# A change to a kernel

A Trainium2 kernel in raw Bass. Each change is traced through the code before it is run; then its result is given, and at the end why.

## The inputs

From the reference program:

~~~python
D_MODEL = 1024
BATCH = 1
SEQ = 256
DEPTH = 2
N_MIXERS = 4
F32 = jnp.float32
ROPE_THETA = 10000.0
DEEPNORM_ALPHA = (2.0 * DEPTH) ** 0.25
DEEPNORM_BETA = (8.0 * DEPTH) ** -0.25
LN_EPS = 1e-5
NEG_INF = -1e30
D_FF = ((8 * D_MODEL + 3 * 256 - 1) // (3 * 256)) * 256
RWKV_HEAD_DIM = 64
RWKV_HEADS = D_MODEL // RWKV_HEAD_DIM
RWKV_LORA_DECAY = 64
RWKV_LORA_ICLR = 64
RWKV_LORA_GATE = 128
RWKV_GN_EPS = 64e-5
GDN_HEAD_DIM = 128
GDN_HEADS = D_MODEL // GDN_HEAD_DIM
GDN_CONV = 4
GDN_CHUNK = 64
GDN_QKV = 3 * GDN_HEADS * GDN_HEAD_DIM
GDN_PROJ = 4 * GDN_HEADS * GDN_HEAD_DIM + 2 * GDN_HEADS
DIFF_HEADS = 8
DIFF_HEAD_DIM = D_MODEL // (2 * DIFF_HEADS)
ATTN_Q_BLOCK = 128
SWA_HEAD_DIM = 64
SWA_Q_HEADS = D_MODEL // SWA_HEAD_DIM
SWA_KV_HEADS = SWA_Q_HEADS // 8
SWA_WINDOW = 128
SWA_QKV = (SWA_Q_HEADS + 2 * SWA_KV_HEADS) * SWA_HEAD_DIM
N_META = 16
BLOCK = 128
SSD_HEADS = 8
SSD_HEAD_DIM = 64
SSD_D = SSD_HEADS * SSD_HEAD_DIM
SSD_GROUPS = 2
SSD_STATE = 64
def setup_inputs(seed=0):
    out = dict(first_inputs(seed))
    for name, value in second_inputs(seed + 1).items():
        if name != "x":
            out[name + "_2"] = value
    return out
def setup_inputs(seed=0):
    import zlib
    import numpy as np
    out = dict(_drawn_inputs(seed))
    spreads = {}
    factors = {'rwkv_w1': 8.0,
     'rwkv_w2': 8.0,
     'rwkv_a0': 5.752,
     'rwkv_k_k': 4.178,
     'rwkv_gn_g': 8.0,
     'rwkv_gn_b': 8.0,
     'gdn_norm_g': 8.0,
     'conv_b_2': 6.205,
     'd_skip_2': 8.0,
     'ssd_norm_g_2': 7.804,
     'fox_f_b_2': 27.984,
     'mla_q_norm_g_2': 8.0,
     'mla_kv_norm_g_2': 8.0}
    for name, (base, spread) in spreads.items():
        noise = np.random.default_rng([zlib.crc32(name.encode()), seed]).standard_normal(out[name].shape)
        drawn = base * np.exp(spread * noise) if base else spread * noise
        out[name] = jnp.asarray(drawn.astype(out[name].dtype))
    for name, factor in factors.items():
        out[name] = (out[name] * factor).astype(out[name].dtype)
    return out
~~~

## The kernel

This version passes the check below. Parts that the changes do not touch are left out, as marked.

~~~python
from contextlib import ExitStack
import numpy as np
import concourse.bass as bass
from concourse import mybir
ALU = mybir.AluOpType
ACT = mybir.ActivationFunctionType
F32 = mybir.dt.float32
F32R = mybir.dt.float32r
AX_X = mybir.AxisListType.X
P = 128
D = 1024
DT = D // P
SEQ = 256
META = 16
TALL = META + SEQ
# ... lines 16 to 18 left out
FT = FF // P
BLOCKS = 16
RING = 5
HIGHS = 3
SLOTS = 10
EPS_LN = 1e-5
# ... lines 25 to 30 stand in the diff
PIECE_SLABS = 4
ADA_SLABS = len(PIECES) * PIECE_SLABS
PROJ_SLABS = 14
def _dense(name, layer, n_tiles, k_tiles):
    return [(name, layer, n, k) for n in range(n_tiles) for k in range(k_tiles)]
def _first_four(tiles, k_tiles):
# ... lines 37 to 90 left out
STAGE_AT = [sum(STAGE_SLABS[x] for x in STAGES[:n]) for n in range(len(STAGES) + 1)]
HIGH_SLOT = {"ffn": 5, "gdn": 7, "mixer": 8}
BETA_AT = [8 * k if k < 4 else 32 + 8 * k for k in range(8)]
def _beta_and_decay(ba):
    full = np.zeros((P, P), np.float32)
    for k, at in enumerate(BETA_AT):
# ... lines 97 to 102 left out
    cols, at = {}, 0
    def add(name, n):
        nonlocal at
        cols[name] = at
        at += n
# ... lines 108 to 133 left out
def constants():
    parts, cols, at = [], {}, 0
    def add(name, a):
        nonlocal at
        a = np.asarray(a, np.float32)
        full = np.zeros((P, a.shape[1]), np.float32)
        full[: a.shape[0]] = a
        cols[name] = at
        at += a.shape[1]
        parts.append(full)
    i = np.arange(P)
    r, c = i[:, None], i[None, :]
    add("ident", r == c)
    add("ones", np.ones((P, P)))
# ... lines 148 to 154 stand in the diff
    add("mean", np.full((P, P), 1.0 / D))
    add("half_mean", np.full((P, P), 2.0 / D))
    add("sign12", np.where(np.arange(12) < 8, 1.0, -1.0)[:, None])
    add("hsel8", np.concatenate([np.repeat(np.arange(8)[None, :] == j, P, 0) for j in range(8)], 1))
    add("reset64", np.broadcast_to((np.arange(SEQ) % 64 != 0)[None, :], (P, SEQ)))
    add("half", np.stack([i < 64, i >= 64], 1))
# ... lines 161 to 165 left out
    add("sel12", np.concatenate([np.repeat(np.arange(12)[:, None] == h, P, 1) for h in range(12)], 1))
    freq = (10000.0 ** (-np.arange(0, 32, 2, dtype=np.float32) / 32)).astype(np.float32)
    ang = (freq[i % 16][:, None] * np.arange(TALL, dtype=np.float32)[None, :]).astype(np.float32)
# ... lines 169 to 178 left out
    add("later64", NEG * (s64 > t64))
    add("less_head_mean", (r == c) - (r // 64 == c // 64) / 64.0)
    cols["_all"] = at
    return cols, np.concatenate(parts, 1)
def stage_tokens(n):
    return SEQ if n < 3 or n == len(STAGES) - 1 else TALL
def after_mixer(l):
    return SEQ if l == DEPTH - 1 else TALL
class Counts:
    def __init__(self):
        self.sent, self.taken, self.last = {}, {}, None
    def sig(self, sem):
        self.sent[sem] = self.sent.get(sem, 0) + 1
        self.last = (sem, self.sent[sem])
        return sem
# ... lines 194 to 196 left out
def first_and_second_block(nc, stream, ada, params, consts, xin, cin, meta, out):
# ... lines 198 to 201 left out
    CC, _ = constants()
    nv, na, ng = nc.vector, nc.scalar, nc.gpsimd
    with ExitStack() as ctx:
# ... lines 205 to 211 left out
        tile_bytes = 4 * TALL
        ctx.enter_context(nc.sbuf_tensor("large", [P, (arena_at - ring_at) // 4 + SLOTS * DT * TALL], F32))
# ... lines 214 to 219 left out
        arena = over("arena", [P, SLOTS, DT, TALL], F32, arena_at)
        arena_parts = over("arena_parts", [P, SLOTS, DT, TALL], F32R, arena_at)
        input_parts = {n: arena_parts[:, slot_] for n, slot_ in (("low", 1), *HIGH_SLOT.items())}
        hidden_parts = {n: over(f"hidden_{n}", [P, FT, TALL], F32R, arena_at + slot_ * DT * tile_bytes)
                        for n, slot_ in (("high", 2), ("low", 6))}
        par = sb("par", [P, PC["_n"]])
        con = sb("con", [P, CC["_n"]])
        cond = sb("cond", [P, DT])
        one = sb("one", [P, 1])
# ... lines 229 to 232 left out
        small = sb("small", [P, 3, TALL])
        silu_t = sb("silu_t", [P, 2, TALL])
        XX = sb("XX", [P, 4, 2, P])
# ... lines 236 to 241 left out
        prob_even = sb("prob_even", [P, 3, TALL])[:, :, :]
        masks = prob_even.rearrange("p a t -> p (a t)")[:, 0:CC["_all"] - CC["_n"]]
        WL = sb("WL", [P, DT, 4])[:, :, :]
        bank = [ctx.enter_context(nc.psum_tensor(f"bank{b}", [P, 512], F32)) for b in range(BANKS)]
# ... lines 246 to 297 left out
        logits_masked, probs_ready, probs_turned = sem("logits_masked"), sem("probabilities_ready"), sem("probabilities_turned")
        value_ready, delta_state = sem("new_values_ready"), sem("delta_state_ready")
        XAS, US = 0, 1
        def x_sums(half, T):
            return acc[:, 0, TALL * half:TALL * half + T]
# ... lines 303 to 306 left out
        def tl(i, j, T=SEQ, t0=0):
# ... lines 308 to 310 left out
        def cm(name, w=P, off=0, rows=P, r0=0):
            return con[r0:rows, CC[name] + off:CC[name] + off + w]
        ident = cm("ident")
        def input_high(stage, k, T):
            return input_parts[stage][:, k, TALL - T:TALL]
        def input_rest(k, T):
            return input_parts["low"][:, k, TALL - T:TALL]
        def input_both(stage, k):
            return arena_parts[:, 1:HIGH_SLOT[stage] + 1:HIGH_SLOT[stage] - 1, k, META:TALL]
# ... lines 320 to 322 left out
            return hidden_parts["high"][:, f, 0:T]
        def hidden_rest(f, T):
            return hidden_parts["low"][:, f, 0:T]
        PK = (0, TALL, TALL + TALL - P)
        flat = lambda s, a, b: arena[:, s].rearrange("p j t -> p (j t)")[:, a:b]
        XD = flat(6, 0, 1536).rearrange("p (n f) -> p n f", n=3)
# ... lines 329 to 335 stand in the diff
        def least(h, i, rows):
# ... lines 337 to 343 stand in the diff
            return masks[:, CC[name] - CC["_n"]:CC[name] - CC["_n"] + w]
        GRAM = flat(3, 0, 2048).rearrange("p (g e c s f) -> p g e c s f", g=2, e=2, c=2, s=2)
        XR = XX.rearrange("p a b f -> p (a b f)").rearrange("p (g e c x f) -> p g e c x f", g=2, e=2, c=2, x=2)
        ZR = ZZ.rearrange("p a f -> p (a f)").rearrange("p (g u f) -> p g u f", g=2, u=4)
        late = con[:, CC["_late"]:CC["_n"]]
        CONDS = silu_t.rearrange("p a t -> p (a t)")[:, 0:32 * DT].rearrange("p (k m) -> p k m", k=DT)
# ... lines 350 to 368 left out
        KEYS = (XX[:, 0:2].rearrange("p n c f -> p n (c f)"), XX[:, 2:4].rearrange("p n c f -> p n (c f)"),
                ZZ.rearrange("p (n c) f -> p n (c f)", n=2), AZ.rearrange("p n c f -> p n (c f)"))
        FIRST_KEYS = XX.rearrange("p n c f -> p n (c f)")
# ... lines 372 to 380 left out
        def xview(T):
            return TALL - T
# ... lines 383 to 385 left out
        def _(sp):
# ... lines 387 to 396 left out
            sp.dma_start(ident, consts[:, 0:P]).then_inc(ident_loaded, 16)
            for a in range(HIGHS):
                ada_slab(a)
            for dst, src in ((par[:, :], params), (arena[:, XAS, :, META:TALL], xin), (arena[:, US, :, 0:META], meta)):
# ... lines 401 to 404 left out
            sp.dma_start(con[:, P:CC["_late"]], consts[:, P:CC["_late"]]).then_inc(consts_loaded, 16)
            sp.dma_start(masks, consts[:, CC["_n"]:CC["_all"]]).then_inc(masks_loaded, 16)
# ... lines 407 to 415 left out
            sp.dma_start(late, consts[:, CC["_late"]:CC["_n"]]).then_inc(late_loaded, 16)
            for s in range(PROJ_SLABS + RING, slabs):
                slab(s)
            for half in range(2):
                js = slice(4 * half, 4 * half + 4)
                sp.wait_ge(output_ready, 4 * half + 4)
                sp.dma_start(out[:, js], arena[:, US, js, META:TALL]).then_inc(stored, 16)
            sp.wait_ge(stored, 32)
        @block.tensor
        def _(eng):
# ... lines 426 to 429 left out
                r = prev[b] or "vector"
                n = pe.nth(free[r][b], 1 if prev[b] else 0)
                prev[b] = None
                return free[r][b], n
            def mm(o, l, r, start=True, stop_=True, hold=False):
                ins = nc.tensor.matmul(o, l, r, start=start, stop=stop_, skip_group_check=True)
# ... lines 436 to 443 stand in the diff
            def closing(b, reader):
                prev[b] = reader
                return full[reader][b]
            def told(b, reader):
                return full[reader][b]
# ... lines 449 to 451 left out
            def w(key):
# ... lines 453 to 455 left out
                assert M[n] == key, (M[n], key)
# ... lines 457 to 462 left out
            def split_block(key):
# ... lines 464 to 466 left out
                assert M[n] == key, (M[n], key)
# ... lines 468 to 484 left out
            def split_product(o, key, x_high, x_low, first, last, signal=None):
                w_high, w_low = split_block(key)
                by_parts(o, w_high, w_low, x_high, x_low, first, last, signal)
            def first_four(stage, tiles, T, signals):
                for b in range(4):
                    eng.wait_ge(*freed(b))
                for k in range(DT):
# ... lines 492 to 494 left out
                    for b, (w_high, w_low) in enumerate(blocks):
# ... lines 496 to 498 left out
                    for b, (w_high, w_low) in enumerate(blocks):
# ... lines 500 to 529 left out
            def shift(T):
                for b in (1, 2, 3):
                    eng.wait_ge(*freed(b))
                mm(bank[3][:, 0:T], cm("half_mean"), x_sums(0, T), True, True, hold=True).then_inc(told(3, "vector"), 1)
# ... lines 534 to 555 left out
            def norm(T):
# ... lines 557 to 561 left out
                mm(bank[4][:, 0:T], cm("mean"), tl(XAS, 7, T, t0), False, True, hold=True).then_inc(told(4, "vector"), 1)
                eng.wait_ge(squared, pe.nth(squared, 8))
                mm(bank[5][:, 0:T], cm("mean"), tl(9, 7, T), False, True, hold=True).then_inc(told(5, "vector"), 1)
# ... lines 565 to 604 left out
            def row_sums(src_slot, b, reader, sel, width, wait=None):
                eng.wait_ge(*freed(b))
                for j in range(DT):
                    m = mm(bank[b][0:width, 0:SEQ], cm(sel, width, width * j), tl(src_slot, j), j == 0,
                           j == 7, hold=j == 7)
                    if j == 7:
                        m.then_inc(told(b, reader), 1)
# ... lines 612 to 670 left out
            for k in range(8):
# ... lines 672 to 674 left out
                if k == 7:
                    m.then_inc(told(4, "scalar"), 1)
            owed.append(lerp_used)
            eng.wait_ge(lerp_ready, pe.nth(lerp_ready, 8))
            for k in range(8):
                wk = ring[:, ((at[0] - 8 + k) // BLOCKS) % RING, (at[0] - 8 + k) % BLOCKS, :]
                m = mm(bank[5][64:128, 0:SEQ], wk[:, 64:128], L[0](k), k == 0, k == 7, hold=k == 7)
                if k == 7:
                    m.then_inc(told(5, "scalar"), 1)
# ... lines 684 to 749 left out
            def turn_unit(g):
                eng.wait_ge(unit_ready[g], pe.nth(unit_ready[g]))
                for u in range(4):
                    for cc in range(2):
# ... lines 754 to 757 left out
                        if last:
                            m.then_inc(told(g, "scalar"), 1)
            def middle(g, l):
# ... lines 761 to 764 left out
                for u in range(4):
                    for cc in range(2):
# ... lines 767 to 770 left out
                        if last:
                            m.then_inc(told(g, "vector"), 1)
            def merged(g, l):
# ... lines 774 to 777 left out
                for u in range(4):
# ... lines 779 to 782 left out
                    for cc in range(2):
# ... lines 784 to 787 left out
                        if last:
                            m.then_inc(told(b, "vector"), 1)
            def solve_sides(g):
                for tau in range(2):
                    b = FACTOR_BANKS[g][tau]
                    eng.wait_ge(*freed(b))
                    for e in range(2):
                        for cc in range(2):
# ... lines 796 to 799 left out
                            if last:
                                m.then_inc(told(b, "scalar"), 1)
            def solve(g):
                for tau in range(2):
                    b = FACTOR_BANKS[g][tau]
                    eng.wait_ge(sides_ready, pe.nth(sides_ready))
                    for e in range(2):
                        for cc in range(2):
# ... lines 808 to 811 left out
                            if last:
                                m.then_inc(told(b, "scalar"), 1)
# ... lines 814 to 881 left out
            def less_mean(q):
# ... lines 883 to 885 left out
                m.then_inc(told(q, "scalar"), 1)
# ... lines 887 to 912 left out
            for j in range(DT):
# ... lines 914 to 917 left out
                for c in (1, 2, 3):
                    for e in range(2):
# ... lines 920 to 923 left out
                        if last:
                            m.then_inc(told(b, "vector"), 1)
# ... lines 926 to 954 left out
            def gate_rows():
                eng.wait_ge(a2p, pe.nth(a2p))
                for n, (row, c) in enumerate(((0, 0), (0, 1), (4, 0), (4, 1), (5, 0), (5, 1))):
                    m = transpose_to(bank[4][:, 8 * n:8 * n + 8], arena[0:8, 9, row, P * c:P * c + P], rows=8,
                                     hold=n == 5)
                    if n == 5:
                        m.then_inc(told(4, "vector"), 1)
# ... lines 962 to 985 left out
            for p in range(2):
# ... lines 987 to 989 left out
                for hb in range(4):
                    for cc in range(2):
# ... lines 992 to 994 left out
                        if last:
                            m.then_inc(told(4, "scalar"), 1)
                for g in range(2):
                    for u in range(4):
                        h, tau = 4 * p + 2 * g + u // 2, u % 2
                        for cc in range(2):
# ... lines 1001 to 1004 left out
                            if last:
                                m.then_inc(told(2 + g, "vector"), 1)
# ... lines 1007 to 1013 left out
                for hb in range(4):
# ... lines 1015 to 1017 left out
                    if hb % 2:
                        m.then_inc(told(b, "scalar"), 1)
# ... lines 1020 to 1035 left out
                for g in range(2):
                    b = 4 + g
                    for u in range(4):
                        for cc in range(2):
# ... lines 1040 to 1042 left out
                            if last:
                                m.then_inc(told(b, "vector"), 1)
                for g in range(2):
                    for u in range(4):
                        for cc in range(2):
# ... lines 1048 to 1050 left out
                            if last:
                                m.then_inc(told(6 + cc, "scalar"), 1)
                for c in range(4):
                    tau, cc = c // 2, c % 2
                    rows, ts = half_rows(cc), slice(64 * c, 64 * c + 64)
                    if c:
# ... lines 1057 to 1059 left out
                        for hb in range(4):
                            m = mm(bank[0][rows, P * hb:P * hb + P], DKEY[:, cc, hb, tau], DSTATE[:, hb], True, True,
                                   hold=hb == 3)
                            if hb == 3:
                                m.then_inc(told(0, "vector"), 1)
# ... lines 1065 to 1071 left out
                    if c < 3:
                        for hb in range(4):
                            m = mm(bank[2][:, P * hb:P * hb + P], DTOK[rows, 2, hb, tau], DNEW[rows, hb, tau], True, True,
                                   hold=hb == 3)
                            if hb == 3:
                                m.then_inc(told(2, "vector"), 1)
# ... lines 1078 to 1082 left out
                    if p and c in (1, 2):
                        eng.wait_ge(head_squared, pe.nth(head_squared))
                        pair_sums(US, c - 1, 5 + c, META)
            for q in (2, 3):
                eng.wait_ge(head_squared, pe.nth(head_squared))
                pair_sums(US, q, 2 + q, META)
# ... lines 1089 to 1092 left out
            T = TALL
            UA = lambda k: tl(US, k, T)
            QT = ((0, 128), (128, 128), (256, 16))
            def by_packed(o, lhs, rhs, hold):
                for i, (s0, sn) in enumerate(QT):
                    m = mm(o[:, s0:T], lhs(i, sn), rhs[0:sn, PK[i]:PK[i] + T - s0], i == 0, i == 2, hold=hold and i == 2)
                return m
            def mixer(l):
                first_four("mixer", [("mix_in", l, n) for n in range(4)], T, [told(b, "vector") for b in B4])
# ... lines 1102 to 1104 left out
                for k in range(8):
                    c = slice(12 * k, 12 * k + 12)
                    by_parts(bank[4][0:12, 0:T], w_high[:, c], w_low[:, c], input_high("mixer", k, T),
                             input_rest(k, T), k == 0, k == 7, told(4, "scalar"))
# ... lines 1109 to 1115 left out
                for k in range(2):
                    m = mm(bank[4][:, 0:T], cm("ones"), tl(6, k, T), k == 0, k == 1, hold=k)
                    if k:
                        m.then_inc(told(4, "vector"), 1)
                mm(bank[5][:, 0:T], cm("ones"), tl(6, 2, T), True, True, hold=True).then_inc(told(5, "vector"), 1)
# ... lines 1121 to 1128 left out
                for i, (s0, sn) in enumerate(QT):
                    for n, row in enumerate((4, 5)):
                        o = 24 * i + 12 * n
                        m = transpose_to(bank[6][0:sn, o:o + 12], arena[0:12, 9, row, s0:s0 + sn], rows=12,
                                         hold=i == 2 and n)
                        if i == 2 and n:
                            m.then_inc(told(6, "vector"), 1)
                eng.wait_ge(a2p, pe.nth(a2p))
                eng.wait_ge(v2p, pe.nth(v2p))
                for i, (s0, sn) in enumerate(QT):
                    b = (2, 3, 6)[i]
                    eng.wait_ge(*freed(b))
                    for j in range(4):
                        m = transpose_to(bank[b][0:sn, P * j:P * j + P], tl(2, j, T)[:, s0:s0 + sn], hold=j == 3)
                        if j == 3:
                            m.then_inc(closing(b, "vector"), 1)
                for i, (s0, sn) in enumerate(QT):
                    b = (7, 0, 1)[i]
                    eng.wait_ge(*freed(b))
                    for n, (s, j) in enumerate(((4, 2), (4, 3), (5, 2), (5, 3))):
                        m = transpose_to(bank[b][0:sn, P * n:P * n + P], tl(s, j, T)[:, s0:s0 + sn], hold=n == 3)
                        if n == 3:
                            m.then_inc(closing(b, "scalar"), 1)
                for g in range(2):
                    for i, (s0, sn) in enumerate(QT):
# ... lines 1154 to 1156 left out
                        m = mm(bank[b][0:sn, o:o + T - s0], tl(8, 4 + g, T)[:, s0:s0 + sn],
                               tl(2, 5, T)[:, s0:T], True, True, hold=i != 1)
                        if i != 1:
                            m.then_inc(closing(b, "vector"), 1)
                def running_sum(h):
# ... lines 1162 to 1166 left out
                    mm(bank[b][:, 0:T], cm("sel12", P, P * h), arena[:, 9, 5, 0:T], True, True,
                       hold=True).then_inc(told(b, "vector"), 1)
                def state_space(j):
# ... lines 1170 to 1172 left out
                    eng.wait_ge(decayed, pe.nth(decayed))
                    for i, (s0, sn) in enumerate(QT):
                        for e in range(2):
                            h, last = 2 * j + e, i == 2 and e
                            m = mm(bank[b][64 * e:64 * e + 64, s0:T], XD[0:sn, i, 64 * h:64 * h + 64],
                                   EE[0:sn, h, PK[i]:PK[i] + T - s0], i == 0, i == 2, hold=last)
# ... lines 1179 to 1185 stand in the diff
                            h, rows = 2 * p + e, half_rows(e)
                            mm(to(e), tl(7, h, T)[rows, q0:kn], tl(4 if h < 4 else 5, h % 4 // 2, T)[rows, 0:kn], True, False)
                        for e in range(2):
                            h = 2 * p + e
                            if h < 4:
                                m = mm(to(e), cm("sel12", qn, P * (8 + h)), arena[:, 9, 6, 0:kn], False, True, hold=i)
                            else:
                                m = mm(to(e), tl(8, h - 4, T)[:, q0:kn], tl(4, 7, T)[:, 0:kn], False, True, hold=i)
                            if i:
                                m.then_inc(told(2 * e + i // 2, "vector"), 1)
# ... lines 1196 to 1218 stand in the diff
                    running_sum(h)
                for b in range(4):
                    eng.wait_ge(*freed(b))
                logits(0)
                running_sum(4)
# ... lines 1224 to 1236 left out
                for p in range(4):
                    for e in range(2):
                        turned(2 * p + e)
                    if p == 1:
                        eng.wait_ge(a2p, pe.nth(a2p))
                        for g, b in enumerate(SSD_SUM_BANKS):
# ... lines 1243 to 1278 left out
        def _(eng):
# ... lines 1280 to 1303 left out
            def weights_high(q):
# ... lines 1305 to 1308 left out
                act(high[:, q % HIGHS], ring[:, s % RING], ACT.Copy).then_inc(a.sig(high_ready), 1)
            def scaled(a_slab):
                at = a_slab % HIGHS
                eng.wait_ge(ada_loaded[at], 16 * (a_slab // HIGHS + 1))
                for half in range(2):
# ... lines 1314 to 1318 left out
                    act(to, ada_ring[:, at, half], ACT.Copy, scale=cond[:, k:k + 1]).then_inc(a.sig(ada_scaled), 1)
            def piece_rows(n):
# ... lines 1321 to 1323 left out
                act(acc[:, n % 2, 0:512], bank[6][:, :], ACT.Copy).then_inc(a.sig(rows_ready), 1)
# ... lines 1325 to 1341 left out
            def ffn(n, T):
                q0 = STAGE_AT[n]
                weights_high(q0 + 2)
                weights_high(q0 + 3)
                for f in range(FT):
                    eng.wait_ge(gate_full, a.nth(gate_full))
                    two_halves = f >= 2 and T == SEQ
                    if two_halves:
                        act(HALF[:, 0], bank[2 * (f % 3)][:, 0:T], ACT.Copy).then_inc(a.sig(half_out), 1)
# ... lines 1351 to 1355 left out
                    if two_halves:
                        eng.wait_ge(up_full, full_up)
                        act(HALF[:, 1], bank[2 * (f % 3) + 1][:, 0:T], ACT.Copy).then_inc(a.sig(half_out), 1)
# ... lines 1359 to 1382 left out
            act(small[64:128, 0, 0:SEQ], bank[5][64:128, 0:SEQ], ACT.Copy).then_inc(a.sig(a2p), 1)
# ... lines 1384 to 1403 left out
            for n in range(8):
                b = B4[n % 4]
                eng.wait_ge(full_for_scalar[b], a.nth(full_for_scalar[b]))
                act(tl(7, n), bank[b][:, 0:SEQ], ACT.Copy).then_inc(a.sig(free["scalar"][b]), 1)
# ... lines 1408 to 1415 left out
            for n in range(8):
                b = B4[n % 4]
                eng.wait_ge(full_for_scalar[b], a.nth(full_for_scalar[b]))
                act(tl(8, n), bank[b][:, 0:SEQ], ACT.Copy).then_inc(a.sig(free["scalar"][b]), 1)
# ... lines 1420 to 1425 left out
            act(small[0:16, 1, 0:SEQ], bank[5][0:16, 0:SEQ], ACT.Copy).then_inc(a.sig(a2p), 1)
# ... lines 1427 to 1438 left out
            for i in range(DT // 2):
                for g in range(2):
                    for tau in range(2):
                        b = 4 + tau
                        eng.wait_ge(full_for_scalar[b], a.nth(full_for_scalar[b]))
                        act(TOKENS[g][:, tau], bank[b][:, 0:384].rearrange("p (n f) -> p n f", n=3), ACT.Copy).then_inc(a.sig(astep), 1)
                        act(SIDES[g][:, tau, :, 0:64], bank[b][:, 384:512].rearrange("p (n f) -> p n f", n=2), ACT.Copy).then_inc(a.sig(free["scalar"][b]), 1)
                for g in range(2):
                    eng.wait_ge(full_for_scalar[g], a.nth(full_for_scalar[g]))
                    act(XR[:, g, :, :, 0], bank[g][:, 0:256].rearrange("p (e c f) -> p e c f", e=2, c=2), ACT.Copy).then_inc(a.sig(turned_ready[g]), 1)
# ... lines 1449 to 1451 left out
                for g in range(2):
                    for tau in range(2):
                        b = FACTOR_BANKS[g][tau]
                        eng.wait_ge(full_for_scalar[b], a.nth(full_for_scalar[b]))
                        act(SIDES[g][:, tau, :, 64:P], bank[b][:, 0:P].rearrange("p (n f) -> p n f", n=2), ACT.Copy).then_inc(a.sig(sides_ready), 1)
                for g in range(2):
                    for tau in range(2):
                        b = FACTOR_BANKS[g][tau]
                        eng.wait_ge(full_for_scalar[b], a.nth(full_for_scalar[b]))
                        act(SOLVED[g][:, tau], bank[b][:, 0:256].rearrange("p (n f) -> p n f", n=2), ACT.Copy).then_inc(a.sig(solved_ready), 1)
                for g in range(2):
                    for cc in (1, 0):
# ... lines 1464 to 1466 left out
                        act(halves(5), bank[b][:, 0:256].rearrange("p (c q f) -> p c q f", c=2, q=2)[:, :, 1], ACT.Copy).then_inc(a.sig(astep), 1)
                        if cc:
                            act(tl(2, j)[:, 64:P], bank[b][:, 256:320], ACT.Copy).then_inc(a.sig(free["scalar"][b]), 1)
                        else:
                            act(halves(2), bank[b][:, 256:512].rearrange("p (c h f) -> p c h f", c=2, h=2)[:, :, 0], ACT.Copy).then_inc(a.sig(a2v if j == DT - 1 else free["scalar"][b]), 1)
# ... lines 1472 to 1494 left out
            for n in range(24):
# ... lines 1496 to 1503 left out
                act(tl((2, 4, 5)[n // 8], n % 8), XX[:, b].rearrange("p a f -> p (a f)"), ACT.Silu).then_inc(a.sig(conv_taken), 1)
# ... lines 1505 to 1521 left out
            for n in range(24, 32):
                b = n % 4
                eng.wait_ge(full_for_scalar[b], a.nth(full_for_scalar[b]))
                act(tl(6, n - 24), bank[b][:, 0:SEQ], ACT.Copy).then_inc(a.sig(free["scalar"][b]), 1)
# ... lines 1526 to 1535 left out
            for p in range(2):
# ... lines 1537 to 1544 left out
                for g in range(2):
                    eng.wait_ge(full_for_scalar[g], a.nth(full_for_scalar[g]))
                    act(XR[:, g, :, :, 0], bank[g][:, 0:256].rearrange("p (e c f) -> p e c f", e=2, c=2), ACT.Copy).then_inc(a.sig(turned_ready[g]), 1)
                eng.wait_ge(ebeta_ready, 2)
                for hb in range(4):
                    b, h = (4, 6, 7, 5)[hb], 4 * p + hb
                    eng.wait_ge(full_for_scalar[b], a.nth(full_for_scalar[b]))
                    for tau in range(2):
                        by = lambda at: at[:, 8 * tau + h:8 * tau + h + 1]
                        act(DTOK[:, 1, hb, tau], bank[b][:, P * tau:P * tau + P], ACT.Copy, scale=by(ebeta)).then_inc(a.sig(astep), 1)
                        act(DTOK[:, 2, hb, tau], bank[b][:, P * tau:P * tau + P], ACT.Copy, scale=by(cols[:, 32:48])).then_inc(a.sig(astep), 1)
                    for tau in range(2):
                        act(DTOK[:, 0, hb, tau], bank[b][:, 256 + P * tau:256 + P * tau + P], ACT.Copy,
# ... lines 1558 to 1561 left out
                for cc in (0, 1):
                    eng.wait_ge(full_for_scalar[6 + cc], a.nth(full_for_scalar[6 + cc]))
                    act(DKEY[:, cc], bank[6 + cc][:, :].rearrange("p (h c f) -> p h c f", h=4, c=2), ACT.Copy).then_inc(a.sig(key_ready), 1)
                for c in range(4):
                    eng.wait_ge(full_for_scalar[1], a.nth(full_for_scalar[1]))
                    act(arena[:, 7, 4 * p:4 * p + 4, 64 * c:64 * c + 64], bank[1][:, 0:256].rearrange("p (h f) -> p h f", h=4), ACT.Copy).then_inc(a.sig(free["scalar"][1]), 1)
                    evacuated = a.last
                    if p and c in (1, 2):
                        pair_scales(US, c - 1, 5 + c, 1.0 / P, cols[:, 61:62], META)
                eng.wait_ge(*evacuated)
                for q in (2 * p, 2 * p + 1):
                    act(arena[:, US, 2 * q:2 * q + 2, META:TALL], arena[:, 7, 2 * q:2 * q + 2, 0:SEQ], ACT.Square).then_inc(a.sig(head_squared), 1)
            for q in (2, 3):
                pair_scales(US, q, 2 + q, 1.0 / P, cols[:, 61:62], META)
            norm(SEQ, next_highs(2)), norm_out(2, SEQ)
            ffn(2, SEQ)
            act(input_parts["ffn"][:, :, 0:META], arena[:, US, :, 0:META], ACT.Copy).then_inc(a.sig(a2g), 1)
            norm(SEQ, next_highs(3)), norm_out(3, SEQ)
            T = TALL
            QT = ((0, 128), (128, 128), (256, 16))
            def mixer(l):
# ... lines 1583 to 1594 left out
                for n in range(13):
# ... lines 1596 to 1600 left out
                    elif n < 6:
                        for e in range(2):
                            act(tl(7, 2 * (n - 4) + e, T), src, ACT.Copy, scale=cm("half_fox", 1, e)).then_inc(a.sig(free["scalar"][b] if e else astep), 1)
                    elif n < 10:
                        act(tl(4, n - 6, T), src, ACT.Copy).then_inc(a.sig(free["scalar"][b]), 1)
                    else:
                        act(tl(4, n - 6, T), src, ACT.Copy).then_inc(a.sig(free["scalar"][b]), 1)
# ... lines 1608 to 1614 left out
                for n in range(2):
                    eng.wait_ge(full_for_scalar[n], a.nth(full_for_scalar[n]))
                    for e in range(2):
                        act(tl(7, 4 + 2 * n + e, T), bank[n][:, 0:T], ACT.Copy, scale=cm("half_mla", 1, e)).then_inc(a.sig(free["scalar"][n] if e else astep), 1)
                for n in range(4):
                    b = (0, 1, 4, 5)[n]
                    eng.wait_ge(full_for_scalar[b], a.nth(full_for_scalar[b]))
                    act(tl(5, n, T), bank[b][:, 0:T], ACT.Copy).then_inc(a.sig(free["scalar"][b] if n < 3 else a2p), 1)
                for i, (s0, sn) in enumerate(QT):
                    b = (7, 0, 1)[i]
                    eng.wait_ge(full_for_scalar[b], a.nth(full_for_scalar[b]))
                    act(FV[0:sn, i], bank[b][0:sn, 0:256], ACT.Copy).then_inc(a.sig(astep), 1)
                    act(MV[0:sn, i], bank[b][0:sn, 256:512], ACT.Copy).then_inc(a.sig(free["scalar"][b]), 1)
                def decays(j):
# ... lines 1629 to 1642 stand in the diff
                    act(tl(US, 4 + p, T), bank[b][:, 0:T], ACT.Copy).then_inc(a.sig(free["scalar"][b]), 1)
                decays(0)
                decays(1)
                exps(0)
                exps(1)
                decays(2)
# ... lines 1649 to 1682 left out
        def _(eng):
# ... lines 1684 to 1781 left out
            def ffn(n, T):
                q0 = STAGE_AT[n]
# ... lines 1784 to 1841 left out
            def lerp_tile(i, s, j):
                nv.scalar_tensor_tensor(out=tl(s, j), in0=tl(9, j), scalar=pc("mu", 8 * i + j),
                                        in1=tl(US, j, SEQ, META), op0=ALU.mult, op1=ALU.add).then_inc(v.sig(lerp_ready), 1)
# ... lines 1845 to 1862 left out
            nv.tensor_scalar(arena[:, XAS, :, 0:META], arena[:, US, :, 0:META], ALPHA, None, ALU.mult).then_inc(v.sig(base_ready), 1)
# ... lines 1864 to 1873 left out
            nv.tensor_tensor(KEY_MEAN, ident, mask64("less_head_mean", P), ALU.subtract).then_inc(v.sig(vstep), 1)
# ... lines 1875 to 1997 left out
            nv.tensor_tensor(HEAD_MEAN, ident, mask64("less_head_mean", P), ALU.subtract).then_inc(v.sig(vstep), 1)
# ... lines 1999 to 2134 left out
            def scaled_pair(q):
                eng.wait_ge(*gated[q])
                eng.wait_ge(head_scaled, v.nth(head_scaled))
                nv.tensor_tensor(two(7, q), two(7, q), arena[:, US, 2 * q:2 * q + 2, META:TALL], ALU.mult).then_inc(v.sig(v2p), 1)
# ... lines 2139 to 2201 left out
            T = TALL
            QT = ((0, 128), (128, 128), (256, 16))
            def mixer(l):
# ... lines 2205 to 2253 left out
                for i, (s0, sn) in enumerate(QT):
                    nv.tensor_copy(TC[0:sn, i, 0:12], bank[6][0:sn, 24 * i:24 * i + 12]).then_inc(v.sig(vstep), 1)
                    nv.tensor_scalar(TC[0:sn, i, 12:24], bank[6][0:sn, 24 * i + 12:24 * i + 24], -1.0, None, ALU.mult).then_inc(v.sig(v2p if i == 2 else vstep), 1)
                eng.wait_ge(*v.last)
                for i, (s0, sn) in enumerate(QT):
                    b = (2, 3, 6)[i]
                    eng.wait_ge(full_for_vector[b], v.nth(full_for_vector[b]))
                    nv.tensor_tensor(XD[0:sn, i].rearrange("p (h f) -> p h f", h=8),
                                          bank[b][0:sn, :].rearrange("p (h f) -> p h f", h=8),
                                          TC[0:sn, i, 0:8].unsqueeze(2).to_broadcast([sn, 8, 64]), ALU.mult).then_inc(v.sig(free["vector"][b]), 1)
                for g in range(2):
                    for i, (s0, sn) in enumerate(QT):
# ... lines 2266 to 2268 left out
                        nv.tensor_tensor(CB[0:sn, g, PK[i]:PK[i] + T - s0], bank[b][0:sn, o:o + T - s0],
                                         cm("until_packed", T - s0, PK[i], sn), ALU.mult).then_inc(v.sig(free["vector"][b] if i != 1 else vstep), 1)
                eng.wait_ge(*v.last)
                def slopes(j):
                    for h in (2 * j, 2 * j + 1):
                        b = (6, 7, 4, 5, 4, 5, 4, 5)[h]
                        eng.wait_ge(full_for_vector[b], v.nth(full_for_vector[b]))
                        for i, (s0, sn) in enumerate(QT):
                            nv.tensor_scalar(EE[0:sn, h, PK[i]:PK[i] + T - s0], bank[b][0:sn, s0:T], decay_col(i, h, sn), 0.0,
                                             ALU.add, ALU.min).then_inc(v.sig(sloped if i == 2 else vstep), 1)
                def weighted(j):
                    eng.wait_ge(decays_ready, v.nth(decays_ready))
                    x = EE[:, 2 * j:2 * j + 2]
                    nv.tensor_tensor(x, x, CB[:, j // 2].unsqueeze(1).to_broadcast([P, 2, 432]), ALU.mult).then_inc(v.sig(decayed), 1)
# ... lines 2283 to 2289 stand in the diff
                        nv.tensor_tensor_reduce(out=prob(h)[0:qn, i, 0:kn], in0=bank[b][0:qn, (0, P, 0)[i]:(0, P, 0)[i] + kn],
                                                in1=cm("hidden_keys", kn, HIDDEN[i], qn), scale=-1.0, scalar=3e38, op0=ALU.add,
                                                op1=ALU.min, accum_out=least(h, i, qn)).then_inc(v.sig(logits_masked), 1)
                def finish(h):
                    eng.wait_ge(a2v, v.nth(a2v, 3))
# ... lines 2295 to 2301 stand in the diff
                eng.wait_ge(*v.last)
                slopes(0)
                slopes(1)
                weighted(0)
                masked(0)
# ... lines 2307 to 2324 left out
                for g, b in enumerate(SSD_SUM_BANKS):
# ... lines 2326 to 2357 left out
        def _(eng):
# ... lines 2359 to 2375 left out
            def stage(n, T, To):
                q0 = STAGE_AT[n]
                weights_low(q0)
                weights_low(q0 + 1)
                eng.wait_ge(input_low, g.nth(input_low, DT))
                weights_low(q0 + 2)
# ... lines 2382 to 2386 left out
                for q in range(q0 + HIGHS, STAGE_AT[n + 1]):
# ... lines 2388 to 2403 left out
            for n in range(len(STAGES)):
                if n == 3:
                    eng.wait_ge(a2g, 1)
                    rest(input_parts["low"][:, :, 0:META], arena[:, US, :, 0:META],
                         input_parts["ffn"][:, :, 0:META].bitcast(F32), meta_low)
                stage(n, stage_tokens(n), stage_tokens(min(n + 1, len(STAGES) - 1)) if STAGES[n] == "mixer" else stage_tokens(n))
def _pack_stream(x):
    def padded(a, rows=P, width=P):
# ... lines 2412 to 2416 left out
    dense = {
        ("rwkv_r", 0): rk[0], ("rwkv_k", 0): rk[1], ("rwkv_v", 0): rk[2],
        ("w1a1", 0): np.concatenate([x["rwkv_w1"][0], x["rwkv_a1"][0]], 1),
        ("w2a2", 0): np.concatenate([x["rwkv_w2"][0], x["rwkv_a2"][0]], 0),
# ... lines 2421 to 2424 left out
    for i in range(DEPTH):
# ... lines 2426 to 2432 left out
        dense["mix_in", i] = np.concatenate([xbc, z, fq, fk, fv, cq, ckv], 1)
# ... lines 2434 to 2447 left out
    for at, (name, layer, n, k) in enumerate(m):
# ... lines 2449 to 2513 left out
~~~

## The check

Each version is built for the chip and then run in the instruction-level simulator with its race detector on. The run must end, and the outputs must be finite and agree with the reference within bounds. A version can fail by a data race, a semaphore race, a deadlock, NaN or inf, wrong values, a read of memory that it has not written, or a refusal by the build. The simulator fills memory that was never written with NaN and refuses most reads of bytes that still belong to an earlier tile. The race detector takes semaphore waits and drains, with what follows from them, as order. Queue order serves between TensorE's matmuls and transposes, except in the row-tile case below; on another engine it does not order a compute instruction's write after an earlier compute instruction's read, whatever the distance. It also counts as data races, when nothing orders them, two engines on one PSUM bank and 32-partition quadrant, reads included; two matmuls from different row tiles of one tiling mode into one bank and quadrant; and two Pool instructions in which different Q7 cores both read or both write the same 16 partitions, the cores being counted from each operand's start partition. A wait on an engine's compute instruction covers its earlier compute instructions. Most reads of SBUF or PSUM bytes last written under another tensor's name are refused, padding included.

## Change 1, to the kernel above

~~~diff
--- before.py
+++ after.py
@@ -25,6 +25,7 @@
 NEG = -1e30
 DECAY_SCALE = float(np.exp(-0.5))
 BANKS = 8
+QUERIES = ((0, META), (META, P), (META + P, P))
 PIECES = [(0, 1), (0, 0)] + [(0, q) for q in range(2, 6)] + [(1, q) for q in range(6)]
 FIRST = 2
 PROJECTION_PIECES = 3
@@ -148,7 +149,7 @@
     at_or_after = np.arange(TALL)[None, :] >= r
     add("until_packed", np.concatenate([at_or_after, at_or_after[:, 0:TALL - P], at_or_after[:, 0:META]], 1))
     key = np.arange(TALL)[None, :]
-    add("hidden_keys", np.concatenate([NEG * (key[:, 0:P] > r), NEG * (key[:, 0:SEQ] > r + P), NEG * (key > r + SEQ)], 1))
+    add("hidden_keys", np.concatenate([NEG * (key[:, 0:q0 + qn] > r + q0) for q0, qn in QUERIES], 1))
     lv = [(r // 2 ** (l + 1) == c // 2 ** (l + 1)) & (r // 2**l % 2 == 1) & (c // 2**l % 2 == 0) for l in range(7)]
     add("hsel", np.concatenate([(np.arange(16)[None, :] == 2 * j + r // 64) for j in range(8)], 1))
     add("hselT", np.concatenate([(np.arange(16)[:, None] == 2 * j + c // 64) for j in range(8)], 1))
@@ -329,7 +330,8 @@
         FV = flat(5, 4 * TALL, 4 * TALL + 768).rearrange("p (n f) -> p n f", n=3)
         MV = flat(3, 4 * TALL, 4 * TALL + 768).rearrange("p (n f) -> p n f", n=3)
         CB = flat(9, 0, 864).rearrange("p (g f) -> p g f", g=2)
-        PKT = XX[:, :, :, :].rearrange("p a b f -> p (a b f)")[:, 0:864].rearrange("p (n f) -> p n f", n=2)
+        TURNED = 464
+        PKT = XX[:, :, :, :].rearrange("p a b f -> p (a b f)")[:, 0:2 * TURNED].rearrange("p (n f) -> p n f", n=2)
         def prob(h):
             o = 8 * 432 + 3 * TALL * (h % 2)
             return (prob_even, arena[:, 2, 4:7])[h % 4] if h % 4 < 2 else spare[:, o:o + 3 * TALL].rearrange("p (i t) -> p i t", i=3)
@@ -337,7 +339,7 @@
             return cols[0:rows, 4 * (h % 4) + i:4 * (h % 4) + i + 1]
         def total(h, i, rows):
             return cols[0:rows, 16 + 4 * (h % 4) + i:17 + 4 * (h % 4) + i]
-        HIDDEN = (0, P, P + SEQ)
+        HIDDEN = (0, META, META + META + P)
         def decay_col(i, h, sn):
             return TC[0:sn, i, 12 + h:13 + h]
         def mask64(name, w=64):
@@ -436,8 +438,8 @@
                 if owed and not hold:
                     ins.then_inc(owed.pop(0), 1)
                 return ins
-            def transpose_to(o, x, rows=P, hold=False):
-                ins = nc.tensor.transpose(o, x, con[0:rows, CC["ident"]:CC["ident"] + rows])
+            def transpose_to(o, x, rows=P, hold=False, r0=0):
+                ins = nc.tensor.transpose(o, x, con[r0:r0 + rows, CC["ident"] + r0:CC["ident"] + r0 + rows])
                 if owed and not hold:
                     ins.then_inc(owed.pop(0), 1)
                 return ins
@@ -1179,7 +1181,7 @@
                             if last:
                                 m.then_inc(closing(b, "vector"), 1)
                 def logits(p):
-                    for i, (q0, qn) in enumerate(QT):
+                    for i, (q0, qn) in enumerate(QUERIES):
                         kn = q0 + qn
                         to = lambda e: bank[2 * e + i // 2][0:qn, (0, P, 0)[i]:(0, P, 0)[i] + kn]
                         for e in range(2):
@@ -1196,23 +1198,23 @@
                 def turned(h):
                     b = 4 + h % 2
                     eng.wait_ge(probs_ready, pe.nth(probs_ready))
-                    for i, (q0, qn) in enumerate(QT):
-                        for kb in range(i + 1):
-                            k0, kn = QT[kb]
-                            o, last = PK[kb] + q0 - k0, (i, kb) == (2, 2)
-                            m = transpose_to(bank[b][0:kn, o:o + qn], prob(h)[0:qn, i, k0:k0 + kn], rows=qn, hold=last)
-                            if last:
-                                m.then_inc(told(b, "scalar"), 1)
+                    for i, k0, kn, r0, rows, o in ((0, 0, META, 0, META, 0), (1, 0, P, 0, P, META), (1, P, META, 96, 32, TALL),
+                                                   (2, 0, P, 0, P, META + P), (2, P, P, 0, P, TALL + 32), (2, SEQ, META, 96, 32, TURNED - 32)):
+                        last = k0 == SEQ
+                        m = transpose_to(bank[b][0:kn, o:o + rows], prob(h)[r0:r0 + rows, i, k0:k0 + kn], rows=rows, hold=last, r0=r0)
+                        if last:
+                            m.then_inc(told(b, "scalar"), 1)
                 def attended(p):
                     b = ATTENDED_BANKS[p]
                     vt = FV if p < 2 else MV
                     eng.wait_ge(*freed(b))
                     eng.wait_ge(probs_turned, pe.nth(probs_turned, 2))
-                    for i, (s0, sn) in enumerate(QT):
+                    for i, sn, q0, qn, o in ((0, META, 0, META, 0), (0, P, META, SEQ, META), (1, META, 112, 32, TALL),
+                                             (1, P, META + P, P, TALL + 32), (2, META, 240, 32, TURNED - 32)):
                         for e in range(2):
                             h, last = 2 * p + e, i == 2 and e
-                            m = mm(bank[b][64 * e:64 * e + 64, s0:T], vt[0:sn, i, 64 * (h % 4):64 * (h % 4) + 64],
-                                   PKT[0:sn, e, PK[i]:PK[i] + T - s0], i == 0, i == 2, hold=last)
+                            m = mm(bank[b][64 * e:64 * e + 64, q0:q0 + qn], vt[0:sn, i, 64 * (h % 4):64 * (h % 4) + 64],
+                                   PKT[0:sn, e, o:o + qn], i == 0, i == 2, hold=last)
                             if last:
                                 m.then_inc(closing(b, "scalar"), 1)
                 for h in range(4):
@@ -1629,14 +1631,14 @@
                     eng.wait_ge(sloped, a.nth(sloped, 2))
                     act(EE[:, 2 * j:2 * j + 2], EE[:, 2 * j:2 * j + 2], ACT.Exp).then_inc(a.sig(decays_ready), 1)
                 def exps(h):
-                    for i, (q0, qn) in enumerate(QT):
+                    for i, (q0, qn) in enumerate(QUERIES):
                         x = prob(h)[0:qn, i, 0:q0 + qn]
                         eng.wait_ge(logits_masked, a.nth(logits_masked))
                         act(x, x, ACT.Exp, scale=-1.0, bias=least(h, i, qn), accum_out=total(h, i, qn)).then_inc(a.sig(a2v), 1)
                 def turned(h):
                     b = 4 + h % 2
                     eng.wait_ge(full_for_scalar[b], a.nth(full_for_scalar[b]))
-                    act(PKT[:, h % 2], bank[b][:, 0:432], ACT.Copy).then_inc(a.sig(probs_turned), 1)
+                    act(PKT[:, h % 2], bank[b][:, 0:TURNED], ACT.Copy).then_inc(a.sig(probs_turned), 1)
                 def attended(p):
                     b = ATTENDED_BANKS[p]
                     eng.wait_ge(full_for_scalar[b], a.nth(full_for_scalar[b]))
@@ -2283,7 +2285,7 @@
                 def masked(h):
                     if h >= 4:
                         eng.wait_ge(probs_turned, 8 * l + h - 3)
-                    for i, (q0, qn) in enumerate(QT):
+                    for i, (q0, qn) in enumerate(QUERIES):
                         kn, b = q0 + qn, 2 * (h % 2) + i // 2
                         if i != 1:
                             eng.wait_ge(full_for_vector[b], v.nth(full_for_vector[b]))
@@ -2295,7 +2297,7 @@
                     sums = cols[:, 16 + 4 * (h % 4):19 + 4 * (h % 4)]
                     nv.reciprocal(sums, sums).then_inc(v.sig(vstep), 1)
                     eng.wait_ge(*v.last)
-                    for i, (q0, qn) in enumerate(QT):
+                    for i, (q0, qn) in enumerate(QUERIES):
                         x = prob(h)[0:qn, i, 0:q0 + qn]
                         nv.tensor_scalar(x, x, total(h, i, qn), None, ALU.mult).then_inc(v.sig(probs_ready if i == 2 else vstep), 1)
                 nv.memset(EE[:, :, 416:432], 0.0).then_inc(v.sig(vstep), 1)
~~~

### Trace

1. The hunks, in order.
   - `QUERIES` = ((0,16),(16,128),(144,128)) is new.
   - Constant `hidden_keys` is cut by `QUERIES`.
   - `TURNED = 464`; `PKT` in `XX` grows from 864 to 928 columns.
   - `HIDDEN` becomes (0, 16, 160).
   - `transpose_to` gains `r0`, which selects a diagonal block of the identity.
   - `logits` (banks 0 to 3) loops over `QUERIES`.
   - `turned` (banks 4 and 5) has six new transposes, two of them from partitions 96:128.
   - `attended` has five products per head into `ATTENDED_BANKS[p]`.
   - ScalarE `exps` and `turned`, and VectorE `masked` and `finish`, follow.

2. Constants. `key[:, 0:q0 + qn] > r + q0` has widths 16, 144 and 272, 432 in all, where 128+256+272 = 656 stood. Offsets are 0, 16 and 160; `META + META + P` is 160. Row r of block i is query q0+r, so the mask hides keys above the query. `cm` finds columns through `CC`, which `constants()` recomputes, so later columns move with it. `con` shrinks by 224 columns. The DMAs use `CC["_late"]`, `CC["_n"]` and `CC["_all"]`. This closes.

3. `PKT` space. `XX` is `[P, 4, 2, P]`, 1024 columns; 2·464 = 928 fits. Whether another mixer value sits in columns 864:928 cannot be read, since those lines are left out. The printed users of `XX` (`XR`, `KEYS`, the convolution) belong to earlier stages.

4. `logits`, by trips.
   - i=0: kn=16, into bank[2e][0:16, 0:16].
   - i=1: kn=144, into bank[2e][0:128, 128:272].
   - i=2: kn=272, into bank[2e+1][:, 0:272].
   
   All fit 512 columns. For one i the first products of both e come before their second ones, in different banks. The `start` of i=1 clears the bits of bank 2e, but i=0's pair is then complete and only bits are cleared, as the Trainium skill's PSUM page states. The row tiles of e=0 and e=1 write banks 2e, so never one bank. `told(2 * e + i // 2)` fires for i=1 and i=2; `masked` waits for i=0 (bank 2e) and i=2 (bank 2e+1). The increment after i=1 covers i=0. Counts stay equal.

5. `masked`, `exps` and `finish`. Reads are `(0, P, 0)[i] : +kn`, the same columns as the writes. For i=0 only 16 rows of `least` and `total` are written. `nv.reciprocal(sums, sums)` reads all 128 rows of three columns. Previously rows 16:128 of the third column were not written by the head; now it is the first column, such as 16 or 20. Are those bytes written? The writer of `cols` columns 16:32 is left out. The printed `gate_rows` fills bank 4 columns 0:48 on 128 partitions, and `cols[:, 32:48]` is read as a scale, which fits a 48-column copy. The results in rows 16:128 are not used: `total(h, i, qn)` reads `0:qn`. No failure is shown.
   
   Semaphores: three `logits_masked` and three `a2v` per head as before, and `probs_ready` once at i=2.

6. Transposes, destinations in bank 4+h%2.
   - Queries 0:16, keys 0:16 go to [0:16, 0:16].
   - Queries 16:144, keys 0:128 go to [0:128, 16:144].
   - prob rows 96:128 of i=1, which are queries 112:144, keys 128:144, go to [0:16, 272:304].
   - Queries 144:272, keys 0:128 go to [0:128, 144:272].
   - The same queries, keys 128:256, go to [0:128, 304:432].
   - prob rows 96:128 of i=2, which are queries 240:272, keys 256:272, go to [0:16, 432:464].
   
   The ranges are disjoint and end at 464. Each source lies inside the 16, 144 or 272 written columns. The identity block is `con[96:128, ident+96:ident+128]`, on the source's partitions; the TensorE page lists 96 as a legal tile start. `last` holds only for k0 = 256, so one `told` per head.

7. Row tiles. The first transpose has K=16 and M=16 at row 0; the third has K=32 and M=16 at row 96. Both are 32-row tiles into bank b, quadrant 0. Can the third overlap the first? Queue order alone does not serve across row tiles. Between them stands the second transpose, K=128 and M=128, in the same bank, which occupies every row group. It is not a different row tile of the same mode from either, so queue order puts it after the first and the third after it. The third and sixth share row tile 96, with full-array transposes between. The order follows by two steps, but it depends on the full-array instruction counting as such a link; this is the doubtful place.

8. Bank reuse after row 96. The sixth transpose is followed by `told(b, "scalar")`, then ScalarE's copy increments `probs_turned`. `attended` waits `pe.nth(probs_turned, 2)`. The loop lines after `turned` are partly left out, but the waits are not altered.

9. The copy `bank[b][:, 0:TURNED]` reads parts that no transpose wrote: rows 16:128 of 0:16, 272:304 and 432:464. Columns 432:464 are newly read. The GDN part reads `bank[b][:, 256 + P * tau:...]` for b in (4, 6, 7, 5) on all partitions, so columns 256:512 of banks 4 and 5 were written before. Low columns were filled by earlier full-height outputs. Bits do not affect a ScalarE read. The copied leftovers are not read: products there use `PKT[0:16, ...]`.

10. `attended`, per e into rows 64e:64e+64.
    - Keys 0:16, queries 0:16, `PKT` 0:16, start.
    - Keys 0:128, queries 16:272, `PKT` 16:272, start.
    - Keys 128:144, queries 112:144, `PKT` 272:304, added.
    - Keys 128:256, queries 144:272, `PKT` 304:432, added.
    - Keys 256:272, queries 240:272, `PKT` 432:464, added.
    
    The second start clears the bits of columns 0:16, whose data is complete and stays. The later three find their bits set in 16:272 and add. The two e write different quadrants. Queries 112:128 against keys 128:144, and 240:256 against 256:272, are masked, so exp gives 0. Each query meets each visible key once. All K ranges start at partition 0, so no different row tiles arise. `last` is reached once, with e=1 of the fifth entry, so `closing` fires once.

11. VectorE's wait `8 * l + h - 3` on `probs_turned` still counts one per head and still covers the transposes reading the reused `prob` buffer. `EE` and its memset use `QT` packing and are untouched.

12. Weighing. Values, masks, counts and sizes agree. The riskiest new access is the transpose from row tile 96 into the bank and quadrant that the row-0 tile has just written; the full 128-row transpose at (1, 0, P, 0, P, META) between them supplies the order. A race there is the first alternative, then unseen use of the tail of `XX`. The forecast is a pass.

Verdict before the run: it passes the check (chance of passing: 68 in 100).

### Result

The version failed with a data race.

~~~text
PsumBankConflict: PSUM bank conflict (core 0): PE WRITE(bank4) and the earlier PE WRITE(bank4) both use PSUM bank 4, partitions 0-31, and nothing orders them: the earlier instruction is PE instruction #8648 and engine PE is only synchronized with PE instructions through #8635. PSUM collision: two Tensor Engine matmuls from different row tiles (stationary operands at SBUF partitions 0 and 96, tiling mode 32x128) write the same PSUM bank quadrant (partitions 0-15 and 0-15) without ordering. The PE array runs different row tiles of one tiling mode concurrently; on trn2 this is NRT error 1004 (PSUM_COLLISION) at 4 or more fp32 columns per matmul and silently wrong sums at 1-2 columns.
Prior Instruction I-10487 :  PE Matmult wait:S[probabilities_ready]>=1 out=[dt.float32@bank4_set:[[512, 16], [1, 16]]] in=[dt.float32@con_set:[[4941, 16], [1, 16]], dt.float32@prob_even_set:[[816, 16], [1, 16]]] start_tensor_calc=True stop_tensor_calc=True is_transpose=True tile_size=(32, 32) tile_position=(0, 0) 
Current Instruction I-10489 :  PE Matmult out=[dt.float32@bank4_set+272:[[512, 16], [1, 32]]] in=[dt.float32@con_set+474432:[[4941, 32], [1, 32]], dt.float32@prob_even_set+78736:[[816, 32], [1, 16]]] start_tensor_calc=True stop_tensor_calc=True is_transpose=True tile_size=(32, 32) tile_position=(96, 0) 
~~~

## Trying a fix

The message pairs I-10487, `turned`'s first transpose (16 rows of `prob_even` at position (0, 0), bank 4 column 0), with I-10489, its third (32 rows at position (96, 0), column 272). Both write partitions 0-15. PE is synchronized only through #8635, before #8648. Step 7 saw the pair but took the full-height transpose between them as a link; it supplies none. The `r0 = 96` entries of change 1 brought the second row tile, and the sixth entry repeats it. A repair can keep both off row tile 96. A 128-row transpose would need 128 columns for each, 656 in all, over the bank's 512. A product of all 128 rows with identity columns 96:128 yields the same 32 columns and spans every row group. The other printed transposes start at row 0.

~~~diff
--- before.py
+++ after.py
@@ -1202,5 +1202,9 @@
                                                    (2, 0, P, 0, P, META + P), (2, P, P, 0, P, TALL + 32), (2, SEQ, META, 96, 32, TURNED - 32)):
                         last = k0 == SEQ
-                        m = transpose_to(bank[b][0:kn, o:o + rows], prob(h)[r0:r0 + rows, i, k0:k0 + kn], rows=rows, hold=last, r0=r0)
+                        to, keys = bank[b][0:kn, o:o + rows], slice(k0, k0 + kn)
+                        if r0:
+                            m = mm(to, prob(h)[:, i, keys], cm("ident", rows, r0), hold=last)
+                        else:
+                            m = transpose_to(to, prob(h)[0:rows, i, keys], rows=rows, hold=last)
                         if last:
                             m.then_inc(told(b, "scalar"), 1)
~~~

Both products now read 128 partitions, so in `turned` only row-0 and full-height tiles write banks 4 and 5, as in the passing kernel. The extra rows of blocks 1 and 2 are written probabilities, finite, and the identity's zeros drop them. Columns, `told` counts and the 464 total stay. Remaining risks are rounding in the float32 product, the unseen use of `XX` columns 864:928, and unwritten leftovers in the copied bank or in `sums`. A pass is likelier. Chance of passing: 77 in 100.

The patched version passed the check.

The pass confirms that, with no tile at row 96 in `turned`, the checker is satisfied and the outputs stay within bounds; it was not run on a chip. The patch cures the fault. It gives up reading 32 rows: two blocks become 128-row products, and `r0` in `transpose_to` lies unused. "656 in all" assumes disjoint columns; later transposes may overwrite excess. That "only row-0 and full-height tiles write banks 4 and 5" says nothing of left-out lines outside `turned`.

## Why change 1 failed

The check lets queue order serve between TensorE's matmuls and transposes except across row tiles of one tiling mode that write one PSUM bank and quadrant. Before the change, each transpose in `turned` took rows from partition 0, through `con[0:rows, ...]`, so queue order served there.

The Trainium skill's PSUM page records error 1004 on silicon for such pairs, and also says that matmuls start and complete in program order. Whether the full-array transpose keeps this pair apart on a chip was not tested here.

The trace in hindsight. Step 7 found the exact pair and closed it wrongly: "so queue order puts it after the first and the third after it." Nothing printed grants that link: across row tiles the check names only waits and drains as order, and between the entries of the `for` tuple there is no `wait_ge`. The step even called it "the doubtful place", and step 12 still rested the pass on it. The same objection applies to the first and sixth transposes; the patched version has neither pair.

Step 4 has a slip in its sentence on row tiles: it names only "banks 2e", but for i=2, as the step's own list says, the code gives `bank[2 * e + i // 2]`, which is 2e+1. The conclusion of separate banks stands.

To carry over. When a change starts a transpose or matmul at a new partition such as 96, list every other TensorE write from a different row tile of the same mode into the same bank and quadrant, and require a wait or an explicit drain between them, or put one of them in another bank or quadrant, or keep them on one row tile or the full array. A full-array instruction in between does not count as order for the checker.
